# A change to a kernel

A Trainium2 kernel in raw Bass. Each change is traced through the code before it is run; then its result is given, and at the end why.

## The inputs

From the reference program:

~~~python
D_MODEL = 1024
BATCH = 1
SEQ = 128
DEPTH = 2
DEC_BATCH = 1
DEC_SEQ = 512
PAST_LEN = 128
GRID_W = 64
N_MIXERS = 2
N_MLA = (DEPTH + 1) // 2
N_CONV = DEPTH // 2
N_HEADS = 8
Q_LORA = 512
KV_LORA = 256
QK_NOPE = 128
QK_ROPE = 64
QK_DIM = QK_NOPE + QK_ROPE
V_DIM = 128
ROPE_THETA = 10000.0
CONV_WIDTH = 31
CONV_PAD = (CONV_WIDTH - 1) // 2
D_FF = ((8 * D_MODEL // 3 + 255) // 256) * 256
Q_BLOCK = 128
EPS = 1e-6
kernel_name = "hybrid_mla_conformer_diffusion_step"
_drawn_inputs = setup_inputs
def setup_inputs(seed: int = 0) -> dict:
    key = jax.random.key(seed)
    ks = iter(jax.random.split(key, 64))
    f32 = jnp.float32
    def w(shape, fan_in, mult=1.0):
        return jax.random.normal(next(ks), shape, f32) * (mult * fan_in ** -0.5)
    def gain(shape):
        return 1.0 + 0.02 * jax.random.normal(next(ks), shape, f32)
    def bias(shape):
        return 0.01 * jax.random.normal(next(ks), shape, f32)
    D = D_MODEL
    return {
        "x_prompt": jax.random.normal(next(ks), (BATCH, SEQ, D), f32),
        "x_sample": jax.random.normal(next(ks), (DEC_BATCH, DEC_SEQ, D), f32),
        "cache_ckv": jax.random.normal(next(ks), (DEC_BATCH, N_MLA, PAST_LEN, KV_LORA), f32),
        "cache_kpe": jax.random.normal(next(ks), (DEC_BATCH, N_MLA, PAST_LEN, QK_ROPE), f32),
        "c": jax.random.normal(next(ks), (DEC_BATCH, D), f32),
        "c_ctx": jax.random.normal(next(ks), (D,), f32),
        "w_mod": w((DEPTH, D, 6 * D), D, 0.5),
        "b_mod": bias((DEPTH, 6 * D)),
        "norm_mix": gain((DEPTH, D)),
        "norm_ffn": gain((DEPTH, D)),
        "mla_w_dq": w((N_MLA, D, Q_LORA), D),
        "mla_q_norm": gain((N_MLA, Q_LORA)),
        "mla_w_uq": w((N_MLA, Q_LORA, N_HEADS * QK_DIM), Q_LORA),
        "mla_w_dkv": w((N_MLA, D, KV_LORA + QK_ROPE), D),
        "mla_kv_norm": gain((N_MLA, KV_LORA)),
        "mla_w_ukv": w((N_MLA, KV_LORA, N_HEADS * (QK_NOPE + V_DIM)), KV_LORA),
        "mla_q_hnorm": gain((N_MLA, QK_DIM)),
        "mla_k_hnorm": gain((N_MLA, QK_DIM)),
        "mla_w_o": w((N_MLA, N_HEADS * V_DIM, D), N_HEADS * V_DIM),
        "conv_w_pw1": w((N_CONV, D, 2 * D), D),
        "conv_b_pw1": bias((N_CONV, 2 * D)),
        "conv_w_dw": w((N_CONV, CONV_WIDTH, D), CONV_WIDTH),
        "conv_b_dw": bias((N_CONV, D)),
        "conv_ln_g": gain((N_CONV, D)),
        "conv_ln_b": bias((N_CONV, D)),
        "conv_w_pw2": w((N_CONV, D, D), D),
        "conv_b_pw2": bias((N_CONV, D)),
        "ffn_w_gate": w((DEPTH, D, D_FF), D),
        "ffn_w_up": w((DEPTH, D, D_FF), D),
        "ffn_w_down": w((DEPTH, D_FF, D), D_FF),
    }
def setup_inputs(seed=0):
    import zlib
    import numpy as np
    out = dict(_drawn_inputs(seed))
    spreads = {}
    factors = {'cache_ckv': 6.065,
     'cache_kpe': 8.0,
     'b_mod': 4.171,
     'norm_mix': 2.968,
     'norm_ffn': 6.611,
     'mla_q_norm': 8.0,
     'mla_kv_norm': 2.949,
     'mla_q_hnorm': 8.0,
     'mla_k_hnorm': 8.0,
     'conv_b_pw1': 64.0,
     'conv_b_dw': 52.423,
     'conv_ln_g': 64.0,
     'conv_ln_b': 64.0,
     'conv_b_pw2': 64.0}
    for name, (base, spread) in spreads.items():
        noise = np.random.default_rng([zlib.crc32(name.encode()), seed]).standard_normal(out[name].shape)
        drawn = base * np.exp(spread * noise) if base else spread * noise
        out[name] = __import__('jax').numpy.asarray(drawn.astype(out[name].dtype))
    for name, factor in factors.items():
        out[name] = (out[name] * factor).astype(out[name].dtype)
    return out
~~~

## The kernel

This version passes the check below. Parts that the changes do not touch are left out, as marked.

~~~python
from contextlib import ExitStack
import numpy as np
import concourse.bass as bass
from concourse import mybir
P = 128
F32 = mybir.dt.float32
F32R = mybir.dt.float32r
I32 = mybir.dt.int32
ALU = mybir.AluOpType
ACT = mybir.ActivationFunctionType
CTX, LAT = 128, 512
TOK = CTX + LAT
PAST = 128
KEYS = CTX + PAST + LAT
D = 1024
KT = D // P
# ... lines 17 to 21 left out
FF = 2816
FT = FF // P
TAPS, PAD = 31, 15
# ... lines 25 to 33 left out
CHALF = (RUN + 1) // 2
# ... lines 35 to 37 left out
DOWN_K = ((6, 6, 6, 4), (6, 6, 6, 4))
# ... lines 39 to 44 left out
UNIT = 2048
# ... lines 46 to 49 left out
FAST_FROM = 2
# ... lines 51 to 54 left out
V1 = {"b_mod": 0, "norm_mix": 96, "norm_ffn": 112}
# ... lines 56 to 75 left out
COLG = 32
GROUPS = P // COLG
N_ROWS = 6
ROW_SLOTS = 4
# ... lines 80 to 85 left out
FIRST_BG = 5
# ... lines 87 to 89 left out
CENTRE_BY_DMA = 2
EARLY = 2
# ... lines 92 to 104 stand in the diff
def tile_order():
    o = [("x", t) for t in range(QT)] + ["vec"]
    o += [("stat", "mix0"), ("turn", "mix0"), ("rb", "mix0"), ("mrow", 0), ("mods", 0), ("mrow", 1), ("mods", 1)]
    o += [("dkv", 0), ("dkv", 1), "late", ("dkv", 2), ("stat", "ck"), ("dq", 0), ("rb", "ck"), "kpstat", ("dq", 1), "kprot"]
# ... lines 109 to 111 left out
    for h in range(HEADS):
        more = h + 1 < HEADS
        rows = h < N_ROWS
# ... lines 115 to 126 left out
        if more:
            last = [("rk", h + 1)] + [("ma", h, 1)] * rows
# ... lines 129 to 132 left out
        for kind, a, _ in ffn_steps(l):
# ... lines 134 to 156 left out
def program(nc, x_prompt, x_sample, cache_ckv, cache_kpe, c, c_ctx, w_mod, b_mod, norm_mix, norm_ffn,
# ... lines 158 to 164 left out
    with ctx:
        base = (nc.sbuf_base + 63) // 64 * 64
        top = [base]
        def region(nbytes):
            at = top[0]
            top[0] += nbytes
            return at
        def sb(name, shape, at, dt=F32):
            return nc.alloc_sbuf_tensor_at(name, shape, dt, offset=at)
        R_ROOT = region(2 * KEYS * 4 + 64)
        R_X, R_HH, R_HL = region(KT * TOK * 4), region(KT * HW * 4), region(KT * HW * 4)
        R_HID = region(2 * HID_ROOM * TOK * 4)
        R_RAW, R_WH, R_WL = region(2 * UNIT * 4), region(2 * UNIT * 4), region(2 * UNIT * 4)
        R_MOD = region(2 * 1024 * 4)
        R_T = [region(TOK * 4) for _ in range(8)]
        R_P, R_PE = region(4 * TOK * 4 + CTX * 4), region(2 * TOK * 4)
        X = sb("X", [P, KT, TOK], R_X)
# ... lines 182 to 192 left out
        MODA = [sb(f"MODA{i}", [P, 512], (R_WH, R_WL)[i // 2] + (i % 2 * UNIT + 1536) * 4) for i in range(ROW_SLOTS)]
# ... lines 194 to 251 left out
        GP = [sb(f"GP{i}", [P, GPW], R_HID + 20480 + 2752 * i) for i in range(2)]
# ... lines 253 to 256 left out
        YACC = [sb(f"YACC{i}", [P, RUN], R_HID + 43776 + 2688 * i) for i in range(2)]
# ... lines 258 to 271 left out
        HALF_K = KT // 2
        quarter = HALF_K * HALF * 4
# ... lines 274 to 280 left out
        def small(name, shape, dt=F32):
            n = 4
            for s in shape[1:]:
                n *= s
# ... lines 285 to 291 stand in the diff
        WTAP = small("WTAP", [P, KT, TAPS])
        SC = small("SC", [P, KT, COLG])
        PICK = small("PICK", [P, COLG])
        PICK2 = small("PICK2", [P, 2, 2])
        MODV = small("MODV", [P, 2, 2, 48])
# ... lines 297 to 302 left out
        KPSS = small("KPSS", [P, 12])
        RQ = [small(f"RQ{i}", [P, 6]) for i in range(2)]
        LNSS = small("LNSS", [P, QT])
        HST = small("HST", [P, 12])
        MAX8 = small("MAX8", [P, QT])
# ... lines 308 to 315 stand in the diff
        def sem(name):
            if name not in sems:
                sems[name] = ctx.enter_context(nc.semaphore(name))
            return sems[name]
# ... lines 320 to 325 left out
        y_shifted = [sem(f"y_shifted{i}") for i in range(KT - 1)]
        y_centred = [sem(f"y_centred{i}") for i in range(KT)]
# ... lines 328 to 335 stand in the diff
        def free_of(name):
            return tile_read[T[name] % 4]
        def filled(eng, name):
            eng.wait_ge(mm_done, T[name] + 1)
# ... lines 340 to 355 left out
        def cols(w, c0, n=256):
# ... lines 357 to 420 left out
        RING_AT = [U[("up", l, FAST_FROM)] for l in range(2)]
# ... lines 422 to 448 left out
        def before(b):
            first = BLK[RING_AT[layer(block_unit[b])]]
# ... lines 451 to 476 left out
        def place_freed(eng, b):
# ... lines 478 to 480 left out
            else:
                first = RING_AT[layer(block_unit[b])]
                filled(eng, unit_last[first - 2 if slot[b] // (RING // 2) == first % 2 else first - 1])
        def block_used(eng, b):
# ... lines 485 to 490 left out
            else:
                kind, l, a = units[u][0]
# ... lines 493 to 496 left out
        def _(sp):
            def late(dst, src):
                sp.dma_start(dst, src).then_inc(sem("late_landed"), 16)
# ... lines 500 to 506 left out
            def load_mods(h, part, c0, n):
                for k in range(KT):
                    w = w_mod[0, k * P:(k + 1) * P, 0:2 * D].rearrange("p (c n) -> p c n", c=2)
                    c = 512 * h + c0
                    sp.dma_start(MODS[h][k][:, :, c0:c0 + n], w[:, :, c:c + n]).then_inc(mods_landed[part][k // 2], 16)
# ... lines 512 to 516 left out
            for i, (name, _, pieces) in enumerate(units):
# ... lines 518 to 531 left out
                for view, src in pieces:
                    sp.dma_start(view(RAW[:, i % 2, :]), src).then_inc(raw_landed[i % 2], 16)
# ... lines 534 to 552 left out
        def _(pool):
# ... lines 554 to 560 left out
                pool.dma_start(QP[1][0:ROPE, :], PEGL[ROPE:P, :]).then_inc(sem("qp_moved"), 16)
            filled(pool, ("dq", QLT - 1))
            for i in range(N_ROWS * KT):
# ... lines 564 to 581 stand in the diff
                pool.dma_start(WL[:, u % 2, :], RAW[:, u % 2, :], accum_op=ALU.add).then_inc(glu_low[u % 2], 16)
            def gated_low(i):
                pool.wait_ge(sem("gp_negated"), i)
                pool.dma_start(GPL[i % 2][:], GP[i % 2][:], accum_op=ALU.add).then_inc(gp_low[i % 2], 16)
            def scaled_taps(i):
                for j in range(ACT_TAPS - 1):
# ... lines 588 to 590 left out
                    pool.dma_start(ZACC[i % 2][:], ZTAP[j][:], accum_op=ALU.add).then_inc(z_added[j], 16)
            def joined(i):
                was_read(pool, ("cv", i))
                pool.wait_ge(sem("taps_added"), i + 1)
                for a, b, s in SEGS:
                    at = a if s == 0 else a + PAD
                    pool.dma_start(Y[:, i, a:b], YACC[i % 2][:, at:at + b - a], accum_op=ALU.add).then_inc(sem("y_joined"), 16)
            def summed(i):
# ... lines 599 to 601 left out
                else:
                    pool.wait_ge(sem("y_summed"), 16 * i)
                    pool.dma_start(SUM[:], Y[:, i, :], accum_op=ALU.add).then_inc(sem("y_summed"), 16)
# ... lines 605 to 617 left out
            for i in range(SUM_BY_DMA):
                pool.dma_start(Y[:, i, :], SHIFT[:], accum_op=ALU.add).then_inc(y_shifted[i], 16)
            was_read(pool, "mu")
            for i in range(CENTRE_BY_DMA, KT):
                if i < KT - 1:
                    pool.wait_ge(sem("sq_made"), SQ_BASE["ln"] + (i + 2 if i < KT - 2 else 1))
                else:
                    pool.wait_ge(sem("last_squared"), 1)
                pool.dma_start(Y[:, i, :], OFFSET[:], accum_op=ALU.add).then_inc(y_centred[i], 16)
            unit_low(KT - 1 + LOW_BY_DMA)
        @block.tensor
        def _(pe):
            mm = nc.tensor.matmul
            n_unit = [0]
            def begin(name):
# ... lines 633 to 653 left out
            def unscaled(name, w, a, wait, between, used=None):
# ... lines 655 to 678 left out
            def pair(names, w, xh, xl, wait, between=None, done=0):
# ... lines 680 to 702 left out
            def quarter_product(out, b, xh, xl, first, after=None):
                pe.wait_ge(sem("block_low"), b + 1)
                wh, wl = ring(WH, b), ring(WL, b)
                for k in range(HALF_K):
                    c = slice(k * P, (k + 1) * P)
                    mm(out, wh[:, c], xh(k), start=first and k == 0, stop=False, skip_group_check=True)
                    mm(out, wh[:, c], xl(k), start=False, stop=False, skip_group_check=True)
                    ins = mm(out, wl[:, c], xh(k), start=False, stop=k == HALF_K - 1, skip_group_check=True)
                return ins
            def fast_pair(kind, l, a):
                u = U[(kind, l, a)]
# ... lines 714 to 762 stand in the diff
            def quarters(rows, g):
                return rows.rearrange("p (t g c) -> p t g c", g=GROUPS, c=COLG)[:, :, g, :]
            def stat(n, before=0, after=0):
                ps = begin(("stat", n))
                hold_clock(ps, before)
# ... lines 768 to 773 left out
            def spread(name, diags, first):
                ps = begin(name)
                for t, d in enumerate(diags):
                    pe.wait_ge(sem("diag_ready"), first + t + 1)
# ... lines 778 to 817 left out
            def first_rows():
                for k in range(0, KT, 2):
                    if k == KT - 2:
                        spread(("rb", "mix0"), diagn, DIAGS["mix0"])
                    if k == 0:
                        rows = begin(("mrow", 0))
# ... lines 824 to 829 left out
            def later_rows(q):
                rows = begin(("mrow", 1)) if q == 0 else tile2(("mrow", 1))
# ... lines 832 to 837 left out
                ins.then_inc(mm_done if q else sem("part_rows"), 1)
# ... lines 839 to 849 left out
            def turn_later(q):
                if q == 0:
                    pe.wait_ge(sem("part_copied"), 1)
                    turn_rows_of(begin(("mods", 1)), 0, range(2)).then_inc(sem("part_turned"), 1)
# ... lines 854 to 888 left out
            def rotate_keys():
                ps = begin("kprot")
                pe.wait_ge(sem("kpg_ready"), 1)
                mm(ps[:, 0, :], ROT[:], KPSQ[:, KEYS - LAT:KEYS], start=True, stop=True).then_inc(mm_done, 1)
# ... lines 893 to 913 left out
            def rotate_queries(h):
                if h % 2 == 0:
                    ps = begin(("rot", h))
                    was_read(pe, ("pe", h))
                    mm(ps[:, 0, :], ROT[:], PEG[:, CTX:TOK], start=True, stop=True).then_inc(mm_done, 1)
            def head_sums(h):
# ... lines 920 to 924 left out
                rows = [ps[COLG * g:COLG * (g + 1), 0, :] for g in range(GROUPS)]
# ... lines 926 to 928 left out
                for g in range(GROUPS):
                    mm(rows[g][:, 0:nq], ONES[lo:hi, 0:COLG], quarters(PESQ[lo:hi, :], g), start=False, stop=True)
                for g in range(GROUPS):
                    ins = mm(rows[g][:, nq:nq + nk], ONES[:, 0:COLG], quarters(KSQ[:], g), start=True, stop=True)
                ins.then_inc(mm_done, 1)
            def modulate(j, step):
# ... lines 935 to 941 stand in the diff
            def turn_rows(j):
                ps = begin(("mb", j))
                pe.wait_ge(sem("pick_made"), 1)
                pe.wait_ge(sem("rows_turned"), j + 1)
                for g in range(GROUPS):
# ... lines 947 to 950 left out
            def spread_parts(name, first, tiles):
                ps = flat(begin(name))
                line = lambda r: r.rearrange("p t c -> p (t c)")
                for i, d in enumerate((DIAGH, DIAGL)):
                    pe.wait_ge(sem("diag_ready"), first + i + 1)
# ... lines 956 to 961 left out
            def values(h):
                ps = begin(("v", h))
                was_read(pe, ("vt", h))
                for t in range(NKT):
                    ins = tr(flat(ps)[:, t * P:(t + 1) * P], VT[:, t * P:(t + 1) * P], EYE[:])
                ins.then_inc(mm_done, 1)
# ... lines 968 to 979 left out
            def turn(h, t):
# ... lines 981 to 1118 left out
                                        pe.wait_ge(sem("hid_ready"), FT * l + f0 + k + 1)
# ... lines 1120 to 1199 left out
            means, rows = begin(("srow", "ln")), begin(("stat", "ln"))
# ... lines 1201 to 1247 left out
        def _(act):
# ... lines 1249 to 1274 left out
            def square(norm, m, src, tiles=KT):
                before = NORMS[norm] - (tiles - 1)
# ... lines 1277 to 1316 left out
            rows = lambda a: a.rearrange("(r p) -> r p", p=P)
# ... lines 1318 to 1352 left out
                    act.wait_ge(sem("part_rows"), 1)
# ... lines 1354 to 1375 left out
            def query_high(m):
# ... lines 1377 to 1379 left out
                A(row2(CQH[:, m, :]), tile2(n)[:, :, 0:HALF], ACT.Copy,
                  scale=VT2[:, V2["q_norm"] + m:V2["q_norm"] + m + 1]).then_inc(sem("cq_hi"), 1)
# ... lines 1382 to 1424 left out
            def values(h):
                n = ("v", h)
                filled(act, n)
                A(VH[:].rearrange("p j v -> p (j v)"), flat(tile2(n))[:, 0:KEYS], ACT.Copy).then_inc(sem("v_hi"), 1)
# ... lines 1429 to 1447 left out
            for h in range(HEADS):
# ... lines 1449 to 1458 left out
                for t in range(QT):
# ... lines 1460 to 1463 left out
                    else:
                        g, c0 = (t - 1) // 2, (t - 1) % 2 * P
# ... lines 1466 to 1516 left out
            def spread_high(l):
                for n, dst, src in ((3, T2H, HFULL[1][:, :, HALF:TOK]), (1, T1H, HFULL[0][:, :, 0:HALF]),
                                    (4, T4H, HFULL[1][:, :, 0:HALF])):
                    act.wait_ge(sem("tx_made"), 4 * l + n)
                    A(dst[:], src, ACT.Copy).then_inc(sem("tx_high"), 1)
# ... lines 1522 to 1525 left out
            def copied(u, i, to, src):
                act.wait_ge(sem("fast_used"), (FAST - 2) * FASTN[u] + i + 1)
                A(to, src, ACT.Copy).then_inc(sem("fast_copied"), 1)
            def first_copied(u):
                kind, l, a = units[u][0]
# ... lines 1531 to 1533 left out
                else:
                    act.wait_ge(sem("hid_ready"), FT * l + a)
                copied(u, 0, (ACTV if kind == "gate" else TMP)[0][:, 0:HALF], tile2((kind, l, a + 1))[:, 0, 0:HALF])
            def fast_copies(u):
                kind, l, a = units[u][0]
                q, b = FASTN[u], BLK[u]
                n1, n2 = (kind, l, a), (kind, l, a + 1)
# ... lines 1541 to 1554 stand in the diff
                round_blocks(u, b + 4 + lead)
                copied(u, 4, dst[1][:, HALF:TOK], ps2[:, 0, 0:HALF])
                round_blocks(u, b + 5 + lead)
                if kind == "gate":
                    act.wait_ge(sem("fast_added"), 2 * q + 2)
# ... lines 1560 to 1564 left out
                    A(ACTV[1][:, 0:HALF], ps2[:, 0, 0:HALF], ACT.Silu).then_inc(free_of(n2), 1)
                    round_blocks(u, b + 7 + lead)
                else:
                    round_blocks(u, b + 6 + lead)
                    act.wait_ge(sem("fast_mult"), 2 * UPS[u] + 2)
                    A(HIDH[:, a % HID_SLOTS, :], TMP[0][:], ACT.Copy).then_inc(sem("hid_hi"), 1)
# ... lines 1571 to 1576 stand in the diff
                    for a, b, s in SEGS:
                        ins = A(ACTV[j][:, a:b], ACTV[j][:, a:b], ACT.Silu, bias=BIAS0[:, j, s:s + 1])
                    ins.then_inc(sem("first_act"), 1)
            def ffn(l):
# ... lines 1581 to 1586 left out
                for kind, a, f0 in ffn_steps(l):
# ... lines 1588 to 1590 left out
                    elif kind == "pair":
# ... lines 1592 to 1611 left out
                        for j in range(2):
                            was_read(act, ("up", l, a + j))
                            A(HIDH[:, (a + j) % HID_SLOTS, :], TMP[j][:], ACT.Copy).then_inc(sem("hid_hi"), 1)
                    else:
                        ending = l == 0 and a == len(DOWN_K[0]) - 1
                        for m in range(KT):
# ... lines 1618 to 1623 stand in the diff
                                was_read(act, ("down", l, a, m))
                                square("mix1", m, X[:, m, :])
# ... lines 1626 to 1646 left out
            def tap_diagonals(i, first=0, end=TAPS):
                for j in range(first, min(end, PE_TAPS[i])):
# ... lines 1649 to 1652 left out
                    A(TDL[:, n % DIAG_SLOTS, :], EYE[:], ACT.Copy, scale=WTL[:, i, j:j + 1]).then_inc(sem("tap_lo"), 1)
# ... lines 1654 to 1669 left out
            def gated(i):
# ... lines 1671 to 1676 left out
                if 0 < i < KT - 1:
# ... lines 1678 to 1680 left out
                    A(GPL[i % 2][:], GPH[i % 2][:].bitcast(F32), ACT.Copy, scale=-1.0).then_inc(sem("gp_negated"), 1)
            def scaled_taps(i):
# ... lines 1683 to 1687 left out
                for z in range(ACT_TAPS - 1):
# ... lines 1689 to 1691 left out
                    A(ZTAP[z][:], GP[i % 2][:, j:j + RUN], ACT.Copy, scale=WTAP[:, i, j:j + 1]).then_inc(sem("z_made"), 1)
            def negated(i):
                u = U[("glu", 0)] + i
                act.wait_ge(hi_done, plain_before(u))
                A(WL[:, u % 2, :], WH[:, u % 2, :].bitcast(F32), ACT.Copy, scale=-1.0).then_inc(sem("unit_negated"), 1)
# ... lines 1697 to 1703 left out
            for i in range(KT):
                n = ("b", i)
                if i:
# ... lines 1707 to 1709 left out
                    c0 = V2["b_pw1"] + KT + i
                    A(row2(ACTV[i % 2][:]), tile2(n)[:, :, 0:HALF], ACT.Sigmoid, bias=VT2[:, c0:c0 + 1]).then_inc(free_of(n), 1)
                gated(i)
                if i == KT - 1:
# ... lines 1714 to 1717 left out
                    A(row2(SHIFT[:]), tile2("shift")[:, :, 0:HALF], ACT.Copy, scale=-1.0 / (SUM_BY_DMA * P)).then_inc(free_of("shift"), 1)
# ... lines 1719 to 1736 left out
            for k in range(KT):
# ... lines 1738 to 1740 left out
                c0 = V2["ln_b"] + k
# ... lines 1742 to 1753 left out
        def _(dve):
            V = nc.vector
            n_lo, n_add, n_chain, n_t, n_part = [0], [0], [0], [0], [0]
            def link(ins):
                n_chain[0] += 1
                ins.then_inc(sem("dve_chain"), 1)
                dve.wait_ge(sem("dve_chain"), n_chain[0])
# ... lines 1761 to 1772 left out
            def weight_sum(u, i):
                a11, a12, a22 = [block_source(BLK[u] + j) for j in (0, 1, 6)]
                a21 = RAW[:, u % 2, :].rearrange("p (k n) -> p k n", k=KT)[:, 0:HALF_K, P:2 * P]
                if FASTN[u]:
                    before = next(v for v in FASTN if FASTN[v] == FASTN[u] - 1)
# ... lines 1778 to 1815 left out
            def turned(n, tiles):
                V.transpose(STURN[:, 0:tiles, :].rearrange("p t c -> p (t c)"), tile2(n)[:, 0, 0:tiles * COLG]).then_inc(free_of(n), 1)
# ... lines 1818 to 1840 left out
            def first_part(n, bank, lo, hi):
                k = slice(lo, hi)
                src = tile2(n)[:, bank, 0:16].rearrange("p (i c s) -> p s c i", i=4, c=2)
                if n == ("mods", 1):
                    src = src[:, :, :, lo - 4:hi - 4]
                by_part = lambda r: r.rearrange("p (c k) -> p c k", c=2)[:, :, k]
                for s in range(2):
                    ins = V.tensor_tensor(by_part(MODV[:, 0, s, 0:2 * KT]), src[:, s], by_part(VT1[:, V1["b_mod"]:V1["b_mod"] + 2 * KT]),
                                          ALU.add)
# ... lines 1850 to 1858 left out
            def mod_read_chunk(n, ch, t0, tiles):
                l, j = divmod(ch, 6)
                filled(dve, n)
                src = tile2(n)[:, 0, 0:2 * tiles].rearrange("p (k s) -> p k s", s=2)
                at = 8 * j + t0
                b = VT1[:, V1["b_mod"] + 48 * l + at:V1["b_mod"] + 48 * l + at + tiles]
# ... lines 1865 to 1870 left out
            def mod_gains(l, j):
                if j in (1, 4):
                    g0 = V1["norm_mix" if j == 1 else "norm_ffn"] + KT * l
                    for s in range(2):
                        ins = V.scalar_tensor_tensor(out=GAIN[:, l, j // 4, s, :], in0=MODV[:, l, s, 8 * j:8 * j + 8], scalar=1.0,
# ... lines 1876 to 1897 stand in the diff
                    V.tensor_tensor(HL[:, :, TOK:TOK + 2], MODV[:, l, :, 24 * half:24 * half + KT].rearrange("p s k -> p k s"),
                                    HH[:, :, TOK:TOK + 2].bitcast(F32), ALU.subtract)
                dve.wait_ge(sem("g_hi"), KT * FIRST[norm] + m + 1)
                for a, b, s in SEGS:
                    ins = V.scalar_tensor_tensor(out=HL[:, m, a:b], in0=X[:, m, a:b], scalar=GAIN[:, l, half, s, m:m + 1],
                                                 in1=HH[:, m, a:b].bitcast(F32), op0=ALU.mult, op1=ALU.subtract)
                ins.then_inc(sem("g_ready"), 1)
            def scaled_first(n, dst, src):
                was_read(dve, n)
                V.tensor_tensor(dst[:], src[:], RSTD[:], ALU.mult).then_inc(sem("first_scaled"), 1)
            def scale_tile(norm_name, l, half, k):
                if k >= 3:
                    dve.wait_ge(sem("h_ready"), KT * APPLY[norm_name] + k - 2)
# ... lines 1911 to 1963 left out
            def hidden_low(l, f, j):
                dve.wait_ge(sem("hid_hi"), FT * l + f + 1)
                V.tensor_tensor(HIDL[:, f % HID_SLOTS, :], TMP[j][:], HIDH[:, f % HID_SLOTS, :].bitcast(F32),
                                ALU.subtract).then_inc(sem("hid_ready"), 1)
            def fast_posts(u):
                kind, l, a = units[u][0]
# ... lines 1970 to 1976 stand in the diff
                def gate_there(n, tile):
                    if a > FAST_FROM:
                        dve.wait_ge(sem("fast_act"), 2 * (GATES[u] - 1) + n)
                    else:
                        was_read(dve, ("gate", l, a + tile))
                lead = LEAD - (3 if u in RING_AT else 0)
                low_blocks(u, b + 1 + lead)
# ... lines 1984 to 1994 stand in the diff
                    gate_there(1, 1)
# ... lines 1996 to 2003 stand in the diff
                    gate_there(2, 0)
                    V.tensor_tensor(TMP[0][:], TMP[0][:], ACTV[0][:], ALU.mult).then_inc(sem("fast_mult"), 1)
                    filled(dve, n2)
                    was_read(dve, ("gate", l, a + 1))
# ... lines 2008 to 2014 stand in the diff
                for k in range(KT):
                    if k + 1 < KT:
                        scale_tile(norm_name, l, half, k + 1)
# ... lines 2018 to 2034 left out
            V.memset(SC[:], 0.0).then_inc(sem("sc_zero"), 1)
# ... lines 2036 to 2039 left out
            V.tensor_reduce(out=PICK[:], in_=EYE[:].rearrange("p (g c) -> p c g", g=GROUPS),
                            op=ALU.add, axis=mybir.AxisListType.X).then_inc(sem("pick_made"), 1)
            V.tensor_reduce(out=PICK2[:], in_=EYE[:].rearrange("p (e c n) -> p c n e", e=2, c=2)[:, :, 0:2, :],
                            op=ALU.add, axis=mybir.AxisListType.X).then_inc(sem("pick_made"), 1)
            for t in range(QT):
                n = ("x", t)
                filled(dve, n)
                V.tensor_copy(X[:, :, t * P:(t + 1) * P], flat(tile2(n)).rearrange("p (k c) -> p k c", c=P)).then_inc(free_of(n), 1)
# ... lines 2048 to 2060 left out
            V.tensor_reduce(out=HST[:, 0:QT], in_=sums, op=ALU.add, axis=mybir.AxisListType.X).then_inc(free_of(n), 1)
# ... lines 2062 to 2090 left out
            dve.wait_ge(sem("part_turned"), 1)
# ... lines 2092 to 2203 left out
            def values(h):
                n = ("v", h)
                dve.wait_ge(sem("v_hi"), h + 1)
                line = lambda r: r.rearrange("p j v -> p (j v)")
                V.tensor_tensor(line(VL[:]), flat(tile2(n))[:, 0:KEYS], line(VH[:]).bitcast(F32), ALU.subtract).then_inc(free_of(n), 1)
# ... lines 2209 to 2232 left out
            for h in range(HEADS):
# ... lines 2234 to 2262 left out
                for t in range(QT):
# ... lines 2264 to 2269 left out
                    else:
                        g, c0 = (t - 1) // 2, (t - 1) % 2 * P
                        V.tensor_tensor(PTL[:, g, :, c0:c0 + P], flat(tile2(n))[:, 0:5 * P].rearrange("p (k q) -> p k q", q=P),
                                        PTH[:, g, :, c0:c0 + P].bitcast(F32), ALU.subtract).then_inc(free_of(n), 1)
# ... lines 2274 to 2296 left out
            def residuals(name, l, which, norm_name, chunk=None):
                nl, half = {"ffn0": (0, 1), "mix1": (1, 0), "ffn1": (1, 1), None: (0, 0)}[norm_name]
                for m in range(KT):
                    if chunk is not None:
                        if m % 2 == 0:
                            low_blocks(U[name(m)], BLK[U[name(m)]] + LEAD)
                        if norm_name == "mix1" and m == MIDWAY:
                            split_units(U[("glu", 0)])
# ... lines 2305 to 2310 stand in the diff
                    if m % 2 == 0 and chunk is None:
                        split_units(U[name(m)] + 1)
                    if norm_name == "mix1" and m == KT - 2:
# ... lines 2314 to 2386 left out
            def joined(i):
# ... lines 2388 to 2390 left out
                for bank, a, b, t in CSEGS:
                    at = a + bank * CHALF
# ... lines 2393 to 2398 left out
            def taps(i, first, end):
                acc, g = YACC[i % 2], GP[i % 2]
# ... lines 2401 to 2446 left out
            for g in range(2):
                rows = EYE[:].rearrange("p (e g c) -> p g c e", e=2, g=2)[:, g, 0:1, :]
# ... lines 2449 to 2451 left out
            def token_sums(b):
                sums = tile2(n)[:, b, 0:3 * P].rearrange("p (i e g c) -> p g i c e", i=3, e=2, g=2)[:, :, :, 0]
                return V.tensor_reduce(out=HST[:, 6 * b:6 * b + 6].rearrange("p (g i) -> p g i", g=2), in_=sums, op=ALU.add,
                                       axis=mybir.AxisListType.X)
# ... lines 2456 to 2511 left out
~~~

## The check

Each version is built for the chip and then run in the instruction-level simulator with its race detector on. The run must end, and the outputs must be finite and agree with the reference within bounds. A version can fail by a data race, a semaphore race, a deadlock, NaN or inf, wrong values, a read of memory that it has not written, or a refusal by the build. The simulator fills memory that was never written with NaN and refuses most reads of bytes that still belong to an earlier tile. The race detector takes semaphore waits and drains, with what follows from them, as order. Queue order serves between TensorE's matmuls and transposes, except in the row-tile case below; on another engine it does not order a compute instruction's write after an earlier compute instruction's read, whatever the distance. It also counts as data races, when nothing orders them, two engines on one PSUM bank and 32-partition quadrant, reads included; two matmuls from different row tiles of one tiling mode into one bank and quadrant; and two Pool instructions in which different Q7 cores both read or both write the same 16 partitions, the cores being counted from each operand's start partition. A wait on an engine's compute instruction covers its earlier compute instructions. Most reads of SBUF or PSUM bytes last written under another tensor's name are refused, padding included.

## Change 1, to the kernel above

~~~diff
--- before.py
+++ after.py
@@ -92,13 +92,21 @@
 N_HALF = 2 * (12 - FIRST_BG)
 MOD_SLOTS = 4
 HOLD = 12
-FAST_AT = tuple((kind, a) for a in range(4, FT, 2) for kind in ("gate", "up"))
+PE_HALVES = {("gate", 4): (0, 1), ("gate", 6): (1, 1), ("gate", 10): (8, 1), ("up", 10): (9, 2), ("gate", 12): (10, 2),
+             ("gate", 16): (11, 1), ("up", 16): (12, 2), ("gate", 18): (13, 2)}
+PE_ORDER = [j for j, _ in PE_HALVES.values()]
+PART_AFTER = (8, 14, 20)
+PART0 = 6
+PE_BEFORE = (2, 5, 8)
+BG_USES = (3, 3, 2)
+SUMS_AT = 400
 def bg_half(l, kind, a):
-    i = FAST_AT.index((kind, a)) if l == 0 and a > FAST_FROM else N_HALF
-    return i if i < N_HALF else None
+    return PE_HALVES.get((kind, a), (None, 0)) if l == 0 else (None, 0)
 def bg_turn(l, kind, a):
-    i = FAST_AT.index((kind, a)) - 1 if l == 0 and a > FAST_FROM else -1
-    return i if 0 <= i < N_HALF else None
+    before = ("gate", a) if kind == "up" else ("up", a - 2)
+    return bg_half(l, *before)[0]
+def bg_part(l, kind, a):
+    return PART_AFTER.index(a) if l == 0 and a in PART_AFTER and kind == "up" else None
 LAST_DOWN = (1, len(DOWN_K[1]) - 1)
 N_VEC = 18
 Y_GROUPS = ((0, 4), (4, 7), (7, 8))
@@ -285,7 +293,8 @@
             at = region((n + 31) // 32 * 32)
             return sb(name, shape, at, dt)
         EYE = small("EYE", [P, P])
-        ROT = small("ROT", [P, P])
+        R_BG = region(6144)
+        ROT = sb("ROT", [P, P], R_BG + 4096)
         ONES = small("ONES", [P, P])
         VT1 = small("VT1", [P, P])
         VT2 = small("VT2", [P, NV2])
@@ -308,8 +317,12 @@
         NB8 = small("NB8", [P, QT])
         SUM8 = small("SUM8", [P, QT])
         REC8 = small("REC8", [P, QT])
-        BGTURN = small("BGTURN", [P, 4, GROUPS, COLG])
-        MODB = [sb(f"MODB{i}", [P, 512], R_ROOT + 2048 * i) for i in range(MOD_SLOTS - 1)] + [small("MODB3", [P, 512])]
+        BGTURN = sb("BGTURN", [P, 4, GROUPS, COLG], R_BG + 4096)
+        BGSUM = small("BGSUM", [P, 2, KT, GROUPS])
+        MODB = [sb(f"MODB{i}", [P, 512], R_ROOT + 2048 * i) for i in range(MOD_SLOTS - 1)] + [sb("MODB3", [P, 512], R_BG)]
+        BGACC = [sb("BGACC0", [P, D], R_ROOT), sb("BGACC1", [P, D], R_BG)]
+        BGW = [sb(f"BGW{i}", [P, D], R_MOD + 2 * quarter + 4096 * s) for i, s in enumerate((2, 0, 1))]
+        assert R_MOD + 2 * quarter + 3 * 4096 <= R_T[6]
         assert top[0] <= nc.sbuf_usable_end
         PS = ctx.enter_context(nc.psum_tensor("PS", [P, 8, 512], F32))
         sems = {}
@@ -328,8 +341,7 @@
         z_added = [sem(f"z_added{j}") for j in range(ACT_TAPS - 1)]
         mods_landed = [[sem(f"mods_landed{h}_{k}") for k in range(KT // 2)] for h in range(3)]
         x_landed = [sem(f"x_landed{t}") for t in range(QT)]
-        moda_landed = [sem(f"moda_landed{i}") for i in range(ROW_SLOTS)]
-        modb_landed = [sem(f"modb_landed{i}") for i in range(MOD_SLOTS)]
+        mod_landed = [sem(f"mod_landed{i}") for i in range(ROW_SLOTS)]
         def tile2(name):
             s = T[name] % 4
             return PS[:, 2 * s:2 * s + 2, :]
@@ -564,18 +576,38 @@
                 if i >= ROW_SLOTS:
                     row_used(pool, i - ROW_SLOTS)
                 j, k = divmod(i, KT)
-                pool.dma_start(MODA[i % ROW_SLOTS][:], w_mod[0, k * P:(k + 1) * P, 2 * D + j * 512:2 * D + (j + 1) * 512]).then_inc(moda_landed[i % ROW_SLOTS], 16)
+                pool.dma_start(MODA[i % ROW_SLOTS][:], w_mod[0, k * P:(k + 1) * P, 2 * D + j * 512:2 * D + (j + 1) * 512]).then_inc(mod_landed[i % ROW_SLOTS], 16)
                 if i == ROW_SLOTS - 1:
                     move_parts(0)
                 if k == KT - 1 and j % 2 == 1:
                     move_parts(j + 1)
             filled(pool, ("rb", "ffn0"))
-            for i in range(N_HALF * KT):
-                j, k = divmod(i, KT)
-                if i >= MOD_SLOTS:
-                    pool.wait_ge(sem("modb_used"), (i - MOD_SLOTS) // GROUPS + 1)
-                l, c0 = divmod(FIRST_BG * D + j * 512, 6 * D)
-                pool.dma_start(MODB[i % MOD_SLOTS][:], w_mod[l, k * P:(k + 1) * P, c0:c0 + 512]).then_inc(modb_landed[i % MOD_SLOTS], 16)
+            def half_loads(first, last):
+                for i in range(KT * first, KT * last):
+                    r, k = divmod(i, KT)
+                    if i >= MOD_SLOTS:
+                        pool.wait_ge(sem("modb_used"), (i - MOD_SLOTS) // GROUPS + 1)
+                    l, c0 = divmod(FIRST_BG * D + PE_ORDER[r] * 512, 6 * D)
+                    pool.dma_start(MODB[i % MOD_SLOTS][:], w_mod[l, k * P:(k + 1) * P, c0:c0 + 512]).then_inc(sem("modb_landed"), 16)
+            def part_load(q, k):
+                l, c0 = divmod((PART0 + q) * D, 6 * D)
+                pool.dma_start(BGW[k % 3][:], w_mod[l, k * P:(k + 1) * P, c0:c0 + D]).then_inc(mod_landed[k % 3], 16)
+            def part_rows(q):
+                pool.wait_ge(sem("hid_ready"), PART_AFTER[q])
+                for k in range(3):
+                    part_load(q, k)
+                for k in range(KT):
+                    pool.wait_ge(sem("bgw_scaled"), KT * q + k + 1)
+                    if k:
+                        pool.dma_start(BGACC[1][:], BGW[k % 3][:], accum_op=ALU.add).then_inc(sem("bgw_added"), 16)
+                        pool.wait_ge(sem("bgw_added"), 16 * ((KT - 1) * q + k))
+                    if k + 3 < KT:
+                        part_load(q, k + 3)
+            for q, n in enumerate(PE_BEFORE):
+                if q:
+                    pool.wait_ge(sem("bg_summed"), q)
+                half_loads(PE_BEFORE[q - 1] if q else 0, n)
+                part_rows(q)
             def unit_low(i):
                 u = U[("glu", 0)] + i
                 pool.wait_ge(sem("unit_negated"), i - LOW_BY_DMA + 1)
@@ -714,49 +746,61 @@
                 assert u == n_unit[0], (kind, l, a)
                 n_unit[0] += 1
                 b, q = BLK[u], FASTN[u]
-                rows, turn = bg_half(l, kind, a), bg_turn(l, kind, a)
+                (rows, at), turn, part = bg_half(l, kind, a), bg_turn(l, kind, a), bg_part(l, kind, a)
                 n1, n2 = (kind, l, a), (kind, l, a + 1)
+                def between(i):
+                    if turn is not None and i == 3:
+                        turn_half_rows(tile2(n1), turn)
+                    if part is not None and i == 3:
+                        part_sums(tile2(n1), part)
+                    if rows is not None and i in (at, at + 4):
+                        half_rows(tile2(n2), rows, (i - at) // 4)
                 copied = lambda n: pe.wait_ge(sem("fast_copied"), 4 * q + n)
                 spread_ready = lambda n: pe.wait_ge(sem("tx_low"), 4 * l + n)
                 h = lambda x, k0, t0: (lambda k: x[:, k0 + k, t0:t0 + HALF])
                 whole = lambda x: (lambda k: x[:, k, :])
                 one = begin(n2)[:, 0, 0:HALF]
                 quarter_product(one, b, h(HH, 0, 0), h(HL, 0, 0), True).then_inc(sem("fast_used"), 1)
-                if turn is not None:
-                    turn_half_rows(tile2(n2), turn)
+                between(0)
                 two = begin(n1)
                 quarter_product(two[:, 0, 0:HALF], b + 1, h(HH, HALF_K, 0), h(HL, HALF_K, 0), True).then_inc(sem("fast_used"), 1)
-                if rows is not None:
-                    if turn is not None:
-                        pe.wait_ge(sem("half_read"), turn + 1)
-                    half_rows(tile2(n2), rows, 0)
+                between(1)
                 copied(1)
                 spread_ready(1)
                 quarter_product(one, b + 2, whole(T2H), whole(T2L), False).then_inc(sem("fast_used"), 1)
+                between(2)
                 spread_ready(2)
                 quarter_product(two[:, 1, 0:HALF], b + 3, whole(T1H), whole(T1L), True).then_inc(sem("fast_used"), 1)
+                between(3)
                 copied(2)
                 spread_ready(3)
                 quarter_product(one, b + 4, h(HH, 0, HALF), h(HL, 0, HALF), False).then_inc(sem("fast_used"), 1)
-                if rows is not None:
-                    half_rows(tile2(n2), rows, 1)
+                between(4)
                 copied(3)
                 quarter_product(two[:, 1, 0:HALF], b + 5, h(HH, HALF_K, HALF), h(HL, HALF_K, HALF), False).then_inc(mm_done, 1)
+                between(5)
                 copied(4)
                 spread_ready(4)
                 quarter_product(one, b + 6, whole(T4H), whole(T4L), False).then_inc(mm_done, 1)
+                between(6)
             def half_rows(ps, j, step):
                 for g in range(GROUPS):
                     k = GROUPS * step + g
-                    i = KT * j + k
-                    pe.wait_ge(modb_landed[i % MOD_SLOTS], 16 * (i // MOD_SLOTS + 1))
+                    i = KT * PE_ORDER.index(j) + k
+                    if g == 0:
+                        pe.wait_ge(sem("modb_landed"), 16 * (i + GROUPS))
                     ins = mm(ps[COLG * g:COLG * (g + 1), 1, :], SC[:, k, :], MODB[i % MOD_SLOTS][:], start=(step == 0), stop=(step == 1))
                 ins.then_inc(sem("modb_used"), 1)
             def turn_half_rows(ps, j):
-                pe.wait_ge(sem("half_turned"), j + 1)
+                pe.wait_ge(sem("half_turned"), PE_ORDER.index(j) + 1)
                 for g in range(GROUPS):
-                    ins = mm(ps[COLG * g:COLG * (g + 1), 1, 0:8], PICK[:], BGTURN[:, :, g, 0:2], start=True, stop=True)
+                    ins = mm(ps[COLG * g:COLG * (g + 1), 0, SUMS_AT:SUMS_AT + 8], PICK[:], BGTURN[:, :, g, 0:2], start=True, stop=True)
                 ins.then_inc(sem("half_summed"), 1)
+            def part_sums(ps, q):
+                pe.wait_ge(sem("bg_summed"), q + 1)
+                for g in range(GROUPS):
+                    ins = mm(ps[COLG * g:COLG * (g + 1), 0, SUMS_AT:SUMS_AT + 2 * KT], PICK[:], BGSUM[:, :, :, g], start=True, stop=True)
+                ins.then_inc(sem("part_picked"), 1)
             def hold_clock(ps, steps):
                 for _ in range(steps):
                     mm(ps[:, 1, 384:512], EYE[:], ONES[:], start=True, stop=True)
@@ -935,7 +979,7 @@
                 ps = begin(("ma", j, step))
                 for g in range(GROUPS):
                     i = KT * j + GROUPS * step + g
-                    pe.wait_ge(moda_landed[i % ROW_SLOTS], 16 * (i // ROW_SLOTS + 1))
+                    pe.wait_ge(mod_landed[i % ROW_SLOTS], 16 * (i // ROW_SLOTS + 1))
                     ins = mm(ps[COLG * g:COLG * (g + 1), 0, :], SC[:, GROUPS * step + g, :], MODA[i % ROW_SLOTS][:],
                              start=True, stop=True)
                 ins.then_inc(mm_done, 1)
@@ -1541,14 +1585,19 @@
                 dst = ACTV if kind == "gate" else TMP
                 ps1, ps2 = tile2(n1), tile2(n2)
                 late = u in RING_AT
+                def added(k):
+                    if l == 0 and a in PART_AFTER:
+                        act.wait_ge(sem("bgw_added"), 16 * ((KT - 1) * PART_AFTER.index(a) + k))
                 lead = LEAD - (3 if late else 0)
                 if late:
                     round_blocks(u, b + 5)
                 else:
+                    added(5 if kind == "gate" else KT - 1)
                     first_copied(u)
                     round_blocks(u, b + 2 + lead)
                 copied(u, 2, dst[0][:, HALF:TOK], ps2[:, 0, 0:HALF])
                 round_blocks(u, b + 3 + lead)
+                added(KT - 2)
                 if q >= 2:
                     act.wait_ge(sem("fast_added"), 2 * (q - 2) + 2)
                 copied(u, 3, P5[q % 2][:], ps1[:, 1, 0:HALF])
@@ -1571,6 +1620,13 @@
                     was_read(act, n2)
                     A(HIDH[:, (a + 1) % HID_SLOTS, :], TMP[1][:], ACT.Copy).then_inc(sem("hid_hi"), 1)
                     round_blocks(u, b + 7 + lead)
+            def part_scaled(q, k):
+                act.wait_ge(sem("bgw_first"), KT * q + k + 1)
+                if k == 0:
+                    act.wait_ge(sem("modb_used"), 2 * PE_BEFORE[q])
+                    if q:
+                        act.wait_ge(sem("bg_summed"), q)
+                A((BGW[k % 3] if k else BGACC[1])[:], BGW[k % 3][:], ACT.Copy, scale=SC[:, k, 1:2]).then_inc(sem("bgw_scaled"), 1)
             def first_gates(l):
                 for j in range(2):
                     act.wait_ge(sem("first_scaled"), FIRST_SCALED[l] + j + 1)
@@ -1618,6 +1674,9 @@
                             if m % 2 == 0:
                                 u = U[("down", l, a, m)]
                                 round_blocks(u, BLK[u] + LEAD)
+                            if l == 0 and not ending:
+                                for k in ((), (0,), (1,), (2,), (3,), (4,), (5,), (6, 7))[m]:
+                                    part_scaled(a, k)
                             if ending and m == MIDWAY:
                                 round_units(U[("glu", 0)])
                             if ending:
@@ -1876,22 +1935,55 @@
                                                      in1=VT1[:, g0:g0 + KT], op0=ALU.add, op1=ALU.mult)
                     link(ins)
             def turn_half(j, ps):
-                dve.wait_ge(sem("modb_used"), 2 * (j + 1))
-                if j:
-                    dve.wait_ge(sem("half_summed"), j)
+                r = PE_ORDER.index(j)
+                dve.wait_ge(sem("modb_used"), 2 * (r + 1))
+                if r:
+                    dve.wait_ge(sem("half_summed"), r)
                 V.transpose(BGTURN[:].rearrange("p i g c -> p (i g c)"), ps[:, 1, :]).then_inc(sem("half_turned"), 1)
             def read_half(j, ps):
-                dve.wait_ge(sem("half_summed"), j + 1)
+                r = PE_ORDER.index(j)
+                dve.wait_ge(sem("half_summed"), r + 1)
                 l, part = divmod(FIRST_BG + j // 2, 6)
                 at = 8 * part + j % 2 * 4
-                src = ps[:, 1, 0:8].rearrange("p (k s) -> p k s", s=2)
+                src = ps[:, 0, SUMS_AT:SUMS_AT + 8].rearrange("p (k s) -> p k s", s=2)
                 b = VT1[:, V1["b_mod"] + 48 * l + at:V1["b_mod"] + 48 * l + at + 4]
                 for s in range(2):
                     ins = V.tensor_tensor(MODV[:, l, s, at:at + 4], src[:, :, s], b, ALU.add)
-                ins.then_inc(sem("half_read"), 1)
+                link(ins)
                 if j % 2:
-                    dve.wait_ge(sem("half_read"), j + 1)
                     mod_gains(l, part)
+            def part_first(q, k):
+                dve.wait_ge(mod_landed[k % 3], 16 * (N_ROWS * KT // ROW_SLOTS + BG_USES[k % 3] * q + k // 3 + 1))
+                acc, w, c = BGACC[0][:], BGW[k % 3][:], SC[:, k, 0:1]
+                if k == 0:
+                    dve.wait_ge(sem("modb_used"), 2 * PE_BEFORE[q])
+                    ins = V.tensor_scalar(acc, w, c, None, ALU.mult)
+                else:
+                    dve.wait_ge(sem("bgw_first"), KT * q + k)
+                    ins = V.scalar_tensor_tensor(out=acc, in0=w, scalar=c, in1=acc, op0=ALU.mult, op1=ALU.add)
+                ins.then_inc(sem("bgw_first"), 1)
+            def part_turned(q, s):
+                if s:
+                    dve.wait_ge(sem("bgw_added"), 16 * (KT - 1) * (q + 1))
+                else:
+                    dve.wait_ge(sem("bgw_first"), KT * (q + 1))
+                    dve.wait_ge(sem("half_summed"), PE_BEFORE[q])
+                for h in range(2):
+                    link(V.transpose(BGTURN[:].rearrange("p i g c -> p (i g c)"), BGACC[s][:, 512 * h:512 * (h + 1)]))
+                    ins = V.tensor_reduce(out=BGSUM[:, s, 4 * h:4 * h + 4, :], in_=BGTURN[:], op=ALU.add, axis=mybir.AxisListType.X)
+                    if s and h:
+                        ins.then_inc(sem("bg_summed"), 1)
+                    else:
+                        link(ins)
+            def part_read(q, ps):
+                dve.wait_ge(sem("part_picked"), q + 1)
+                l, part = divmod(PART0 + q, 6)
+                src = ps[:, 0, SUMS_AT:SUMS_AT + 2 * KT].rearrange("p (s k) -> p k s", s=2)
+                b = VT1[:, V1["b_mod"] + 48 * l + 8 * part:V1["b_mod"] + 48 * l + 8 * part + 8]
+                for s in range(2):
+                    ins = V.tensor_tensor(MODV[:, l, s, 8 * part:8 * part + 8], src[:, :, s], b, ALU.add)
+                link(ins)
+                mod_gains(l, part)
             def gain_low(norm, m, l, half):
                 if m == 0:
                     dve.wait_ge(sem("shift_hi"), FIRST[norm] + 1)
@@ -1970,7 +2062,7 @@
                 q, b = FASTN[u], BLK[u]
                 n1, n2 = (kind, l, a), (kind, l, a + 1)
                 up = kind == "up"
-                rows, turn = bg_half(l, kind, a), bg_turn(l, kind, a)
+                rows, turn, part = bg_half(l, kind, a)[0], bg_turn(l, kind, a), bg_part(l, kind, a)
                 dst = TMP if up else ACTV
                 ps1, ps2 = tile2(n1), tile2(n2)
                 left, right = slice(0, HALF), slice(HALF, TOK)
@@ -1984,11 +2076,13 @@
                 dve.wait_ge(sem("fast_used"), (FAST - 2) * q + 2)
                 dve.wait_ge(sem("fast_copied"), 4 * q + 1)
                 V.tensor_tensor(dst[0][:, left], ps1[:, 0, 0:HALF], dst[0][:, left], ALU.add).then_inc(sem("fast_added"), 1)
-                if turn is not None:
-                    read_half(turn, ps2)
                 low_blocks(u, b + 4 + lead)
                 dve.wait_ge(sem("fast_copied"), 4 * q + 4)
                 V.tensor_tensor(dst[1][:, right], dst[1][:, right], P5[q % 2][:], ALU.add).then_inc(sem("fast_added"), 1)
+                if turn is not None:
+                    read_half(turn, ps1)
+                if part is not None:
+                    part_read(part, ps1)
                 low_blocks(u, b + 5 + lead)
                 if up:
                     dve.wait_ge(sem("fast_added"), 2 * q + 2)
@@ -1996,8 +2090,6 @@
                     V.tensor_tensor(TMP[1][:, right], TMP[1][:, right], ACTV[1][:, right], ALU.mult).then_inc(sem("fast_mult"), 1)
                 filled(dve, n1)
                 V.tensor_tensor(dst[0][:, right], ps1[:, 1, 0:HALF], dst[0][:, right], ALU.add).then_inc(free_of(n1), 1)
-                if rows is not None:
-                    turn_half(rows, ps2)
                 low_blocks(u, b + 6 + lead)
                 if up:
                     was_read(dve, n1)
@@ -2008,7 +2100,11 @@
                     V.tensor_tensor(TMP[1][:, left], ps2[:, 0, 0:HALF], ACTV[1][:, left], ALU.mult).then_inc(free_of(n2), 1)
                     for j in range(2):
                         hidden_low(l, a + j, j)
+                if rows is not None:
+                    turn_half(rows, ps2)
                 low_blocks(u, b + 7 + lead)
+                if l == 0 and not up and a in PART_AFTER:
+                    part_turned(PART_AFTER.index(a), 1)
             def apply(norm_name, l, half, midway=None):
                 was_read(dve, ("rb", norm_name))
                 scale_tile(norm_name, l, half, 0)
@@ -2305,6 +2401,11 @@
                     elif m == 0:
                         split_units(U[name(m)] + 1)
                     residual(name(m), m, l, which)
+                    if chunk is not None and l == 0 and not norm_name:
+                        for k in ((), (0,), (1,), (2,), (3,), (4,), (5,), (6, 7))[m]:
+                            part_first(chunk, k)
+                        if m == KT - 1:
+                            part_turned(chunk, 0)
                     if norm_name and m:
                         add_square(norm_name, m - 1)
                         gain_low(norm_name, m - 1, nl, half)
~~~

### Trace

1. The hunks, in order.
 - Constants: `FAST_AT` gives way to `PE_HALVES` (a unit (kind, a) to its half j and a step index), `PE_ORDER`=[0,1,8,9,10,11,12,13], `PART_AFTER`=(8,14,20), `PE_BEFORE`=(2,5,8), `BG_USES`, `SUMS_AT`=400.
 - Memory: `R_BG` 6144 bytes holds `MODB3` (0-2047), `ROT` (4096, 512 bytes) and `BGTURN` (4096-6143). `BGACC0` lies on `R_ROOT` 0-4095 over MODB0/1, `BGACC1` on `R_BG` 0-4095 over MODB3. `BGW0..2` lie in `R_MOD`+2*quarter.
 - Semaphores: `mod_landed[4]` replaces `moda_landed`; a single `modb_landed` replaces four.
 - Pool: `half_loads`, `part_load`, `part_rows`.
 - PE: `between(0..6)`, `half_rows`, `turn_half_rows` (now bank 0 of n1's pair, columns 400-407), `part_sums` (columns 400-415).
 - ACT: `added`, `part_scaled`. DVE: `turn_half`, `read_half`, `part_first`, `part_turned`, `part_read`, with new call places.

2. Coverage of modulation chunks. The old halves 0..13 are chunks 5..11. The new PE halves 0,1 are chunk 5, and 8..13 are chunks 9,10,11. `PART0`=6 with q=0..2 gives chunks 6,7,8. All seven chunks are present. `mod_gains(l, part)` runs for odd j: 1→l 0 part 5; 9→part 3; 11→part 4; 13→part 5. `part_read` calls it for parts 0,1,2. Parts 1 and 4 get gains once each.

3. `bg_turn`. For ("up",4): before=("gate",4), half 0. For ("gate",6): before=("up",4), not in the table, None. For ("up",6): half 1. ("up",10): half 8; ("gate",12): before ("up",10), half 9; ("up",12): 10; ("up",16): 11; ("gate",18): 12; ("up",18): 13. Each half is turned once, in `PE_ORDER`. Parts are picked at ("up",8), ("up",14), ("up",20), where `bg_turn` looks up gate 8, 14, 20: none. SUMS_AT columns therefore serve one user per unit.

4. Are all those units fast pairs? FT=22, and `RING_AT` starts at ("up", l, `FAST_FROM`) with `FAST_FROM`=2, so the fast units run from ("up",2) to a=20. `DOWN_K`[0]=(6,6,6,4): down chunks end at 6, 12, 18, 22 hidden tiles if pairs start at 0. `ffn_steps` is left out, but chunk a of 0,1,2 has `part_scaled(a,k)`, and `part_rows(q)` waits `hid_ready >= PART_AFTER[q]` = 8, 14, 20. `hid_ready` reaches 8 after the up pair at a=6, which suggests that down chunk 0 runs after pair 6 and before gate 8. The same gap fits 14 and 20. The DVE issues `part_turned(q,1)` at the end of gate 8, 14, 20, after `part_first` in chunk q.

5. `half_loads` and counts. q=0: i=0..15. Waits `modb_used >= (i-4)//4+1`: at i=15, 3. Half r increments it twice, so r=0,1 give 4. Slot i%4 is reused after the step reading it: i=4 needs step 0. `half_rows` reads i..i+3 after `modb_landed >= 16*(i+4)`. Can a later load fill the count? At step 0 the wait is 64 and load 4 cannot issue before `modb_used` 1, which follows that step. So only loads 0-3 contribute, and each wait is exact. For the second step, i=4: 128 with loads 4..7 only possible. Each wait here names the total of all loads that can have been issued by then, so it is met only by the full sum. Closed.

6. Across groups, half 8 is r=2, i=16..39, issued after `bg_summed >= 1` and `modb_used >= 4` (first wait (12)//4+1=4). `MODB0,1` lie under `BGACC0`, `MODB3` under `BGACC1`. `bg_summed` comes from the last reduction of `part_turned(q,1)`. That instruction follows the transposes of BGACC1 by `link`, and those of BGACC0 by the earlier `part_turned(q,0)`, linked too. So the DMA overwriting follows every accumulator read. In the other direction, `part_first(q,0)` waits `modb_used >= 2*PE_BEFORE[q]` = 4, 10, 16, every half read; ACT's k=0 waits the same.

7. Name rule: a read of bytes last written under another name. `MODB` is fully rewritten before each read; `BGACC0` and `BGACC1` are wholly written at k=0. `MODB3` is under `BGACC1` 0-2047 only. `ROT` shares with `BGTURN`: `ROT` must no longer be read when `turn_half(0)` writes. `rotate_queries` is in the layer 0 attention and `rotate_keys` before it; FFN comes later. Ordering of that write after PE's ROT reads: `dve` waits `modb_used`, a PE increment after all earlier PE instructions. Closed. Is BGTURN's previous region size right? 4*4*32*4=2048 bytes: 4096+2048=6144. Fits.

8. `mod_landed` counts. MODA: `N_ROWS*KT`=48 loads over four slots, 12 each. `part_first` waits `16*(12 + BG_USES[k%3]*q + k//3 + 1)`. Slot 0 takes k=0,3,6 (3), slot 1 k=1,4,7 (3), slot 2 k=2,5 (2). q=0,k=0: 208; k=3: 224; q=1,k=0: 16*(12+3+1)=256; q=2,k=5 on slot 2: 16*(12+4+1+1)=288. Correct. One load per slot is in flight, since k+3 is issued after `bgw_scaled` for k.

9. BGW reuse: `part_load(q,k+3)` overwrites BGW[k%3] after `bgw_scaled >= 8q+k+1` and `bgw_added >= 16*(7q+k)`. The DVE read: `part_scaled(q,k)` waits `bgw_first >= 8q+k+1` first, so the load follows. For k=0 no accumulate, and ACT reads BGW0 before `bgw_scaled`. Next q's first loads come after k=7 finished. For q=0, bytes earlier held whatever is in R_MOD and beyond up to `R_T[6]`.

10. What occupies `R_MOD`+2*quarter to `R_T[6]`? HALF is 320 at most by TOK=640 (HALF=TOK//2), HALF_K=4, so quarter=4*320*4=5120 bytes; 2*quarter=10240; plus 12288 = 22528. R_MOD is 8192 bytes and each R_T 2560: R_T[6] starts at 8192+15360=23552. The assertion holds. The range 10240-22528 covers part of R_T[0] to R_T[5]. Does a fast-pair buffer lie there: TMP, ACTV, P5, T1H, T2H, T4H? Their addresses are on left out lines. The code's own `added` waits answer which: ACT waits `bgw_added` before `first_copied` (writes ACTV[0]/TMP[0]), and before copy 3 (writes P5). So BGW does overlap with those buffers.

11. Match the waits. In gate a=8 `added(5)` precedes `first_copied`, writing ACTV[0]; `added(KT-2)`=6 precedes P5. In up, `added(7)` precedes writing TMP[0]. BGW order: BGW0 at +8192, BGW1 at +0, BGW2 at +4096. `bgw_added`=5 means k=5 (BGW2) done with its last use; 6 means k=6 (BGW0) done; 7 means k=7 (BGW1) done. So ACTV should lie in BGW2 (14336-18432), P5 in BGW0 (18432-22528), TMP in BGW1 (10240-14336). With R_T at 2560 each from 8192: TMP would be R_T[1],[2] (10752-15872), ACTV R_T[3],[4] (15872-20992), P5 from R_T[5]. 12. Chain for parts. DVE `part_first(q,7)` at m=7 needs load 7, which needs `bgw_scaled` for k=4 and its accumulate; ACT gives that at m=5. No wait in Pool, ACT or DVE points forward, so no cycle is seen. Operands are legal: `SC[:, k, 0:1]` fp32, SBUF all round. `BGACC1` accumulates are serialised by `bgw_added`.

13. `turn_half` moved after `free_of(n2)` in an up unit. Could PE reuse bank 1 of n2 too early? The next unit has the other two of the four slots, and its `between(3)` waits `half_turned >= r+1`. Every half is turned in the unit straight after, so the slot's next `begin` comes later on PE. Closed.

14. The sums in bank 0 of n1. PE at `between(3)` writes `ps[..., 0, SUMS_AT:SUMS_AT + 8]` (or 16 columns) with ps=`tile2(n1)`. Columns 400-415 miss 0:HALF, and no later product accumulates in that bank. But DVE reads the same bank: `V.tensor_tensor(dst[0][:, left], ps1[:, 0, 0:HALF], ...)`, after `fast_used >= (FAST-2)*q+2` and `fast_copied >= 4*q+1`. Is that read ordered before the PE write?

15. PE's waits between the second product and `between(3)`: `copied(1)`, which is `fast_copied >= 4q+1`, an ACT increment the DVE read also merely follows; `spread_ready(1)` and `(2)`, from the layer's start; `block_low >= b+3`, `b+4`; `modb_landed`, in the units whose half starts at `between(2)`; then `half_turned` or `bg_summed`, raised in the preceding unit. Does `block_low` help? DVE runs `low_blocks(u, b + 1 + lead)` before the read, and `LEAD - 3` as a lead implies LEAD of at least 3, so block b+3 is lowered before the read. `copied(2)` comes after `between(3)`, and ACT's copy 2 does not wait on this `fast_added`.

16. The reverse order is no better: the DVE read waits for product two only, so the summing matmuls may run during it. First trip: ("up",4), turn=0: PE writes all four quadrants of ps1 bank 0 at columns 400-407, DVE reads columns 0-319 of the same bank on 128 partitions. The Trainium skill's PSUM page says disjoint columns of one bank and quadrant still collide. The old place, bank 1 of n2, had no such reader.

17. Weighing. Counts, aliases and waits of the accumulation path hold as far as printed; the BGW neighbours rest on unseen addresses. The unordered pair of steps 14 to 16 is met first, at ("up",4) of layer 0, and no printed wait closes it. The forecast is a data race on a PSUM bank between TensorE's summing matmuls and VectorE's read.

Verdict before the run: it fails with a data race (chance of passing: 13 in 100).

### Result

The version failed with a data race.

~~~text
PsumBankConflict: PSUM bank conflict (core 0): PE WRITE(PS) and the earlier DVE READ(PS) both use PSUM bank 4, partitions 0-31, and nothing orders them: the earlier instruction is DVE instruction #732 and engine PE is only synchronized with DVE instructions through #728.
Prior Instruction I-17191 : DVE TensorTensor wait:S[fast_copied]>=9 out=[dt.float32@TMP0_82_set:[[640, 128], [1, 320]]] in=[dt.float32@PS_set+2048:[[4096, 128], [1, 320]], dt.float32@TMP0_82_set:[[640, 128], [1, 320]]] op=AluOpType.add  update:S[fast_added]++1
Current Instruction I-4547 :  PE Matmult wait:S[half_turned]>=1 out=[dt.float32@PS_set+2448:[[4096, 32], [1, 8]]] in=[dt.float32@BGTURN_216_set:[[512, 128], [128, 4], [1, 2]], dt.float32@PICK_199_set:[[32, 128], [1, 32]]] start_tensor_calc=True stop_tensor_calc=True tile_size=(128, 32) tile_position=(0, 0) 
~~~

## Trying a fix

Steps 14 to 16 found it. DVE #732 is the add of `ps1[:, 0, 0:HALF]` into TMP0 at ("up",4), where `fast_copied` 9 gives q=2; PE's `turn_half_rows` writes bank 4, columns 400-407, having waited only `half_turned`. The repair must order `part_sums` too.

~~~diff
--- before.py
+++ after.py
@@ -750,4 +750,6 @@
                 n1, n2 = (kind, l, a), (kind, l, a + 1)
                 def between(i):
+                    if i == 3 and (turn is not None or part is not None):
+                        pe.wait_ge(sem("fast_added"), 2 * q + 1)
                     if turn is not None and i == 3:
                         turn_half_rows(tile2(n1), turn)
~~~

The read itself raises `fast_added` to 2q+1, so both summing groups now follow it. No cycle is expected: the read needs product two, ACT's first copy and `low_blocks(u, b + 1 + lead)`, none of which should need product five. The second add waits for copy 4, hence comes after this wait, so the count is exact. The remaining risk is a second fault hidden by the first, chiefly in BGW's neighbours on left-out lines. Chance of passing: 68 in 100.

The patched version failed with a data race.

~~~text
RaceCondition: Single-core race (core 0)
WRITE(ACTV0_84) without proper synchronization with prior op WRITE(BGW0_224) which is Activation instruction #434, but this WRITE is only synchronized with Activation instructions through #433.
Prior Instruction I-13670 : ACT Activation wait:S[bgw_first]>=7 out=[dt.float32@BGW0_224_set:[[1024, 128], [1, 1024]]] in=[dt.float32@BGW0_224_set:[[1024, 128], [1, 1024]], 0, dt.float32@SC_198_set+193:[[256, 128], [1, 1]], 0] func=ActivationFunctionType.Copy  update:S[bgw_scaled]++1
Current Instruction I-13677 : ACT Activation wait:S[fast_used]>=26 out=[dt.float32@ACTV0_84_set:[[640, 128], [1, 320]]] in=[dt.float32@PS_set+1024:[[4096, 128], [1, 320]], 0, 1, 0] func=ActivationFunctionType.Copy  update:S[fast_copied]++1
~~~

### A second try, on top of the first

The first fault is gone: the run is past ("up",4), and another race shows. `SC+193` is row 6, column 1, so the prior write is `part_scaled(0, 6)`, ACT #434. `fast_used` 26 is 5*5+1, so the current one is `first_copied` of the unit with q=5, ("gate",8), and its ACTV0 overlaps BGW0. `added(5)` covers accumulates only up to k=5 (BGW2), hence ACT #433. BGW0's last use is k=6 and BGW1's k=7; the tuple (2, 0, 1) puts BGW0, not BGW2, under ACTV0, which breaks step 11's match. The later accumulate also reads BGW0. The copy needs a count of 6 at least. The addresses of ACTV, TMP and P5 are on left-out lines, so the safe count is `KT - 1`, when no BGW tile has a use left; it serves all the unit's copies.

~~~diff
--- before.py
+++ after.py
@@ -1595,5 +1595,5 @@
                     round_blocks(u, b + 5)
                 else:
-                    added(5 if kind == "gate" else KT - 1)
+                    added(KT - 1)
                     first_copied(u)
                     round_blocks(u, b + 2 + lead)
~~~

All seven accumulates of the chunk then precede the gate unit's first copy, and `bgw_added` also carries ACT's scalings, k=7 included. No cycle is expected: ACT issues every `part_scaled` in the down chunk before this wait, and Pool needs nothing of the gate unit for the accumulates. The copy's readers already follow `fast_copied`. What remains is an overlap with the spread tiles, or a DVE or PE access ordered by neither wait, on left-out lines. Chance of passing: 72 in 100.

The patched version passed the check.

The pass confirms that the two waits together satisfy the check; neither fault remains there, and the patched version was not run on a chip. The `fast_added` wait is exact. The other adds more order than its pair needs: BGW1 ends 4096 bytes before BGW0 begins, so 6 would do for ACTV0. The gate unit's first copy now also waits for the seventh accumulate, which this pair does not need, and `added(KT - 2)` is now redundant. "having waited only `half_turned`": PE had also waited `copied(1)`, `spread_ready` and `block_low`. "not BGW2" guesses at a left-out address.

## Why change 1 failed

Disjoint columns do not help: TensorE and VectorE need an order on one bank and quadrant, by the check's rule and the Trainium skill's PSUM page. Before, the sums used bank 1 of `tile2(n2)`, away from this read. A chip is exposed too: the page reports `PSUM_COLLISION` and wrong reads if the two overlap.

The second rule: off TensorE, a compute instruction's write to aliased bytes must be ordered after the old tile's last use, by a wait or an explicit drain, or by what follows from them. The BGW tiles are new.

The trace in hindsight. The forecast was right, and by a real cause. Steps 14 to 16 decided it, naming the bank, the read and the first trip, ("up", 4).

Steps 6, 11 and 16 contain false words. Step 6, "half 8 is r=2, i=16..39": half 8 is loads 16 to 23; 16 to 39 covers three halves. Step 16, "the DVE read waits for product two only": it also waits `fast_copied >= 4*q+1`.

The first result settles step 15's doubt about `block_low`: it does not order that read. Steps 10 and 11 guessed unprinted buffer addresses, step 13 guessed the slot order, and step 4's chunk layout rested on left-out lines.

The second run refutes step 11's placing of ACTV at 15872: ACTV0 would then end at 18432, where BGW0 begins, yet the two overlap. Step 11 took the gate unit's `added(5)` as evidence of the layout, so it missed the second fault; step 17 left the BGW neighbours open.

To carry over. When a small matmul result is moved into spare columns of a PSUM bank, list every other engine's access to that bank and find what orders each one, a wait or what follows from waits; disjoint columns within a quadrant are no protection. Where tiles share bytes, work out from the addresses which tile's last use a wait must count; the wait itself is no proof of the layout.
